# A change to a kernel

A Trainium2 kernel in raw Bass. Each change is traced through the code before it is run; then its result is given, and at the end why.

## The inputs

From the reference program:

~~~python
D_MODEL = 1024
BATCH = 1
SEQ = 512
DEPTH = 1
DEC_BATCH = 8
DEC_SEQ = 1
PAST_LEN = 512
PAGE_SIZE = 128
D_MIX = D_MODEL
H_A = 6
DK_A = 64
DV_A = 64
CHUNK_A = 64
H_B = 6
DK_B = 32
DV_B = 64
H_C = 4
DH_C = 64
DILATED_PAIRS = ((128, 1), (512, 4), (2048, 16))
QB_C = 128
QB_B = 128
N_GROUPS = 4
EXPERTS_PER_GROUP = 4
N_EXPERTS = N_GROUPS * EXPERTS_PER_GROUP
TOP_K_IN_GROUP = 2
D_FF_E = 512
PLE_DIM = 256
RMS_EPS = 1e-6
MASK_VALUE = -1e30
COL_SIZES = (H_A * DK_A, H_A * DK_A, H_A * DV_A, H_A * DV_A,
             H_B * 2 * DK_B, H_B * 2 * DK_B, H_B * DV_B,
             H_C * DH_C, H_C * DH_C, H_C * DH_C,
             H_C * DH_C, H_C * DH_C, H_C * DH_C,
             H_C * DH_C, H_C * DH_C, H_C * DH_C)
N_IN = 2 * H_A * DK_A + 2 * H_A * DV_A + 2 * H_B * 2 * DK_B + H_B * DV_B + 3 * len(DILATED_PAIRS) * H_C * DH_C
kernel_name = 'hybrid_hgrn2_diffattn_dilated_hmoe_step'
~~~

The reference program's inputs, by name, type and shape:

~~~text
x_prompt: float32 [1, 512, 1024]
x_sample: float32 [8, 1, 1024]
state_hgrn: float32 [1, 8, 6, 64, 64]
cache_k_diff: float32 [1, 40, 128, 6, 2, 32]
cache_v_diff: float32 [1, 40, 128, 6, 64]
cache_win128: float32 [1, 8, 128, 2, 4, 64]
cache_win512: float32 [1, 8, 512, 2, 4, 64]
cache_win2048: float32 [1, 8, 512, 2, 4, 64]
page_table: int32 [8, 4]
p_prompt: float32 [1, 1, 512, 256]
p_sample: float32 [1, 8, 1, 256]
norm_mix: float32 [1, 1024]
w_in: float32 [1, 1024, 4992]
hgrn_lb_logits: float32 [1, 384]
hgrn_norm: float32 [1, 64]
diff_lambda: float32 [1, 4, 32]
diff_norm: float32 [1, 64]
w_out: float32 [1, 1024, 1024]
norm_ffn: float32 [1, 1024]
router_group_w: float32 [1, 1024, 4]
router_group_b: float32 [1, 4]
router_expert_w: float32 [1, 1024, 16]
router_expert_b: float32 [1, 16]
moe_w_gate: float32 [1, 16, 1024, 512]
moe_w_up: float32 [1, 16, 1024, 512]
moe_w_down: float32 [1, 16, 512, 1024]
norm_ple: float32 [1, 1024]
ple_w_gate: float32 [1, 1024, 1024]
ple_w_proj: float32 [1, 256, 1024]
norm_final: float32 [1024]
~~~

## The kernel

This version passes the check below. Parts that the changes do not touch are left out, as marked.

~~~python
import numpy as np
import concourse.bass as bass
from concourse import mybir
from contextlib import ExitStack
F32 = mybir.dt.float32
BF16 = mybir.dt.bfloat16
I32 = mybir.dt.int32
U8 = mybir.dt.uint8
ALU = mybir.AluOpType
ACT = mybir.ActivationFunctionType
AX = mybir.AxisListType
P = 128
D = 1024
DC = D // P
SEQ = 512
NT = SEQ // P
NS = 8
NTOK = SEQ + NS
N_IN = 4992
SLAB = 384
# ... lines 21 to 24 left out
HA = HB = 6
HC = 4
# ... lines 27 to 39 left out
CAPW = FF * DC * 2 + D * FC
# ... lines 41 to 51 left out
PART = 2
PE_STEPS = ("lev_mm", "kt", "h_out", "h_state", "dst_v", "dst_o")
# ... lines 54 to 61 stand in the diff
        col = s * SLAB
        if s < 7:
            kinds = ("FM", "FM", "TM", "TM", "FM", "FM", "TM")[s]
            if kinds == "FM":
                units += [("FM", s, c * P, P, (s, c)) for c in range(3)]
            else:
                units += [("TM", s, 0, SLAB, (s, i)) for i in range(NT)]
        else:
            g, half = divmod(col - C_COL, 768)
            if half == 0:
                units += [("FM", s, c * P, P, (7 + g, c)) for c in range(3)]
            else:
                units += [("FM", s, 0, P, (7 + g, 3))]
                units += [("TM", s, P, 2 * P, (7 + g, i)) for i in range(NT)]
        units.append(("SM", s, 0, SLAB, None))
        units[-1], units[-2] = units[-2], units[-1]
    out = []
    for n, un in enumerate(units):
        out.append(un)
        if n and units[n - 1][0] == "SM":
            out.append(("SS", units[n - 1][1], 0, SLAB, None))
    if out[-1][0] == "SM":
        out.append(("SS", out[-1][1], 0, SLAB, None))
    return out
def unit_marks(units):
    last = {sl: max(u for u in range(len(units)) if units[u][1] == sl and units[u][0] != "SS") for sl in range(NSLAB)}
    summed = {units[u][1]: u for u in range(len(units)) if units[u][0] == "SS"}
    return last, summed
# ... lines 90 to 95 left out
def schedule(units):
    last, summed = unit_marks(units)
    steps, todo = [], [(u, c, c + PART) for u, un in enumerate(units) for c in ((0,) if un[0] == "SS" else range(0, DC, PART))]
    def project_one():
        u, c0, c1 = todo.pop(0)
        steps.append(("proj", u, c0, c1))
        at = ORDER.index(units[u][1])
        if u == last[units[u][1]] and c1 == DC and at + 2 < NSLAB:
            steps.append(("slab", at + 2))
            if at < 8:
                steps.extend([("copy", 1 + x, at) for x in range(2)])
            elif at < 10:
                steps.extend([("copy", 0, 4 * (at - 8) + x) for x in range(4)])
    def project(upto):
        while todo and todo[0][0] <= upto:
            project_one()
    def weave(seq, share):
        owed = 0
# ... lines 114 to 122 left out
    steps.append(("samp_t",))
    project(last[1] + 2)
    steps.append(("act_fn",))
    project(last[1] + 4)
    steps.append(("log_f",))
    project(max(last[2], summed[2]))
    steps.append(("state_in",))
# ... lines 130 to 132 left out
    h.append(("lev_d", 0))
    for i in range(NT):
        h += [("io_a", i), ("lev_mm", i, 0), ("io_b", i)]
        for l in range(1, LEVELS + 1):
            j = i * LEVELS + l - 1
            if j + 1 < nlev:
                h.append(("lev_d", j + 1))
            h += [("lev_q", j), ("lev_cp", i, l - 1), ("lev_mm", i, l)]
            if l == 3:
                h.append(("kt", i))
# ... lines 143 to 145 left out
    steps.append(("state_out",))
    project(last[6])
    nd = NT * HB
    d = []
    for n in range(nd + 2):
        if n < nd:
            d.append(("d_s", n))
        if 1 <= n <= nd:
            d.append(("d_t", n - 1))
        if n >= 2:
            d.append(("d_pv", n - 2))
    c = []
    nc_ = 4 * NT
    for n in range(nc_ + 2):
        if n < nc_:
            c.append(("c_s", n))
        if 1 <= n <= nc_:
# ... lines 163 to 177 stand in the diff
            at_q = k + Q_LAG
            steps += [("q_out",), ("cached", 0, 0), ("cached", 1, 0)]
        if at_q is not None and keys and k >= at_q:
            b = keys[0][1]
# ... lines 182 to 215 stand in the diff
        def sb(name, shape, dt=F32):
# ... lines 217 to 222 left out
        EXPERT = sb("EXPERT", [P, 2 * CAPW])
        slab = [EXPERT[:, k * DC * SLAB:(k + 1) * DC * SLAB].rearrange("p (c n) -> p c n", c=DC) for k in range(2)]
        at0 = 2 * DC * SLAB
        cF = EXPERT[:, at0:at0 + 12 * SEQ].rearrange("p (g q t) -> p g q t", g=NG, q=4)
        at0 += 12 * SEQ
        iT = EXPERT[:, at0:at0 + NT * SLAB].rearrange("p (i n) -> p i n", i=NT)
        at0 += NT * SLAB
        gT = EXPERT[:, at0:at0 + (NT + 1) * SLAB].rearrange("p (i n) -> p i n", i=NT + 1)
        at0 += (NT + 1) * SLAB
        bvT = EXPERT[:, at0:at0 + NT * SLAB].rearrange("p (i n) -> p i n", i=NT)
        at0 += NT * SLAB
        cvT = EXPERT[:, at0:at0 + NT * NG * 256].rearrange("p (g i n) -> p g i n", g=NG, i=NT)
        at0 += NT * NG * 256
        stS = EXPERT[:, at0:at0 + NS * SLAB // 2].rearrange("p (b c v) -> p b c v", b=NS, c=3)
        at0 += NS * SLAB // 2
        kdil = [EXPERT[:, at0 + k * NG * 256:at0 + (k + 1) * NG * 256].rearrange("p (g n) -> p g n", g=NG)
                for k in range(2)]
        at0 += 2 * NG * 256
        S = EXPERT[:, at0:at0 + SLAB].rearrange("p (c n) -> p c n", c=3)
        at0 += SLAB
        blk = EXPERT[:, at0:at0 + P]
        at0 += P
        Sadd = EXPERT[:, at0:at0 + SLAB].rearrange("p (c n) -> p c n", c=3)
        at0 += SLAB
        xS = EXPERT[:, at0:at0 + DC * 32].rearrange("p (c t) -> p c t", c=DC)
# ... lines 248 to 250 left out
        XM = sb("XM", [P, NT + 1, D])
# ... lines 252 to 256 left out
        dF_ = sb("dF", [P, 6 * SEQ])
        dF = dF_[:].rearrange("p (a c t) -> p a c t", a=2, c=3)
        rw = sb("rw", [P, DC, 20])
        rbias = sb("rbias", [P, 20])
        wk = sb("wk", [P, 2, 3 * SEQ])
        work, work2 = wk[:, 0], wk[:, 1]
        PT = sb("PT", [P, 2, SEQ])
# ... lines 264 to 276 left out
        ps = ctx.enter_context(nc.psum_tensor("ps", [P, 8, 512], F32))
# ... lines 278 to 290 left out
        one_col = small[:, 400:416]
        sel4 = small[:, 184:192]
# ... lines 293 to 299 stand in the diff
        k0 = 2 * PAGES * SLAB
        st0 = 2 * DC * SLAB + 12 * SEQ + 2 * NT * SLAB + (NT + 1) * SLAB + NT * NG * 256
        qrep = [aF_[:, k0:k0 + NQ], EXPERT[:, st0:st0 + NQ]]
        SC = aF_[:, k0 + NQ:k0 + NQ + 96].rearrange("p (g r) -> p g r", g=NG)
        SD = EXPERT[:, 2 * DC * SLAB + 12 * SEQ + 1152:2 * DC * SLAB + 12 * SEQ + 1536].rearrange("p (j r) -> p j r", j=PAGES)
# ... lines 305 to 307 left out
        assert k0 + PAST + 1 + NDIL + NG <= 9 * NTOK - 2 * SLAB
# ... lines 309 to 315 stand in the diff
        mB = ds[0:96, 16:24]
# ... lines 317 to 331 left out
        names = """act_seq dve_seq pool_seq cload nload consts rstd_ok xn_ok xt_pe xt_ok gain_pe gain_ok unit_pe unit_ok outs
# ... lines 333 to 335 left out
            kr_pe kr_ok  stload kused bq_ok q_st dec_row pv_pe pv_ok dec_pe row_ok
            ot_pe dec_done vb_pe kv_ok s_new s_o_pe s_o_ok
            ro_sq ro_e ro_ok mt_pe mt_ok woload woload_last wo_pe hres_ok n2_e u_ok u_st ut_pe ut_ok rl_pe  rt_e gexp
# ... lines 339 to 341 left out
        S_ = {n: sem(n) for n in names}
        xload = [sem(f"xload{i}") for i in range(NT + 1)]
        slabload = [sem(f"slabload{k}") for k in range(2)]
        kr_out = [sem(f"kr_out{k}") for k in range(2)]
# ... lines 346 to 350 left out
        W = [EXPERT[:, k * CAPW:(k + 1) * CAPW] for k in range(2)]
# ... lines 352 to 359 stand in the diff
        xg = [aflat[:, k * D:(k + 1) * D] for k in range(2)]
        xgT = [aflat[:, (2 + k) * D:(3 + k) * D].rearrange("p (c t) -> p c t", c=DC) for k in range(2)]
        hb = [dflat[:, k * FF:(k + 1) * FF] for k in range(2)]
        hT = [dflat[:, (2 + k) * FF:(3 + k) * FF].rearrange("p (c t) -> p c t", c=FC) for k in range(2)]
        yb_ = [wflat[:, k * D:(k + 1) * D] for k in range(2)]
        Ub = [wflat[:, k * D:(k + 1) * D] for k in range(3)]
        RT = [aflat[:, k * D:(k + 1) * D].rearrange("p (c t) -> p c t", c=DC) for k in range(4)]
        u2d = dram("u2d", [NTOK, D])
        q_d = dram("q_d", [NS, NQ])
        Yd = dram("Yd", [MAXT * P, D])
# ... lines 370 to 404 left out
        ple_ = EXPERT[:, 0:DC * D].rearrange("p (c n) -> p c n", c=DC)
        nfin = EXPERT[:, DC * D:(DC + 1) * D]
        q0 = CAPW
        hnT = [EXPERT[:, q0 + k * D:q0 + (k + 1) * D].rearrange("p (c t) -> p c t", c=DC) for k in range(2)]
        q0 += 2 * D
        sig = [EXPERT[:, q0 + k * D:q0 + (k + 1) * D] for k in range(2)]
        z0 = CAPW + 2 * DC * FF
        plp_ = EXPERT[:, z0:z0 + PC * D].rearrange("p (c n) -> p c n", c=PC)
        z0 += PC * D
        prow = [EXPERT[:, z0 + k * PLE:z0 + (k + 1) * PLE] for k in range(T5)]
        z0 += T5 * PLE
        pTt = [EXPERT[:, z0 + k * PLE:z0 + (k + 1) * PLE].rearrange("p (c t) -> p c t", c=PC) for k in range(2)]
        assert z0 + 2 * PLE <= at0 - DC * 32
        xflat = xT[:].rearrange("p c t -> p (c t)")
        pproj = [xflat[:, k * D:(k + 1) * D] for k in range(NT)] + [samp_[:, N_IN - D:N_IN]]
        assert off[0] <= N_IN - D
        PTf = PT[:].rearrange("p a n -> p (a n)")
        ybuf = [[aflat[:, k * D:(k + 1) * D] for k in range(2)], [aflat[:, (2 + k) * D:(3 + k) * D] for k in range(2)]]
        UNITS = projection_units()
        NU = len(UNITS)
        LASTU, SUMU = unit_marks(UNITS)
# ... lines 426 to 428 left out
        PART0_LAST = max(SUMU[sl] for sl in range(NSLAB) if sl not in LATER)
# ... lines 430 to 432 left out
        CW = 256 + 2 * HC
        assert NT * CW <= DC * NTOK - NS * SLAB
        resid = xflat0[:, 0:NT * CW].rearrange("p (r n) -> p r n", r=NT)
        res_d = dram("res_d", [SEQ, CW])
# ... lines 437 to 441 left out
        MT_BANK = [2, 4, 2, 4, 0]
# ... lines 443 to 448 stand in the diff
        def f2(ap, n):
# ... lines 450 to 453 left out
        def _(sp):
# ... lines 455 to 463 left out
            def load_slab(at):
                if at >= 2:
                    sp.wait_ge(S_["unit_pe"], 1 + LASTU[ORDER[at - 2]])
# ... lines 467 to 487 left out
            def q_out():
                sp.wait_ge(S_["unit_ok"], SUMU[11] + 1)
# ... lines 490 to 496 left out
            def cached(b, kv):
# ... lines 498 to 500 left out
                elif kv == 1 and b < 2:
                    sp.wait_ge(S_["kused"], NS - 1 + b)
                elif kv == 1:
# ... lines 504 to 515 left out
                if kv == 0:
                    sp.dma_start(qrep[buf], q_d[b:b + 1, :].to_broadcast([P, NQ])).then_inc(ld, 16)
# ... lines 518 to 524 stand in the diff
                    c = C_COL + g * 768 + 256
                    out(o["win_sample"][g][0, :, WIN[g] - 1].rearrange("b k h d -> b (k h d)"), samp[:, c:c + 512])
                for i in range(NT):
                    out(o["v_diff_prompt"][0, 0, i * P:(i + 1) * P].rearrange("t h d -> t (h d)"), bvT[:, i])
                    for g in range(NG):
                        lo = i * P - (SEQ - WIN[g])
                        if lo >= 0:
                            rows_ = (o["win_prompt"][g][0, 0, lo:lo + P, 1].rearrange("t h d -> t (h d)") if g == 0 else
                                     o["win_prompt"][g][0, 0, :, 1].rearrange("(s r) h d -> r s (h d)", r=4)[i])
                            out(rows_, cvT[:, g, i])
            does = dict(slab=load_slab, copy=copy, state_in=state_in, state_out=state_out, q_out=q_out, cached=cached,
                        outputs=outputs)
            for step, *arg in STEPS:
                if step in does:
                    does[step](*arg)
# ... lines 540 to 548 stand in the diff
                sp.dma_start(XM[0:tile_rows(i), i, :], src).then_inc(xload[i], 16)
            sp.wait_ge(S_["outs"], 16 * n_out)
            wsrc = dict(wg=a["moe_w_gate"][0].rearrange("e (c p) n -> p (e c) n", p=P),
                        wu=a["moe_w_up"][0].rearrange("e (c p) n -> p (e c) n", p=P),
                        wd=a["moe_w_down"][0].rearrange("e (c p) n -> p (e c) n", p=P))
# ... lines 554 to 559 stand in the diff
                sp.dma_start(prow[i][0:tile_rows(i), :], src).then_inc(S_["pload"], 16)
            for k in ("wg", "wu"):
                sp.dma_start(wdst[k][1], wsrc[k][:, nch[k]:2 * nch[k]]).then_inc(wload[k][1], 16)
            for i in range(NT + 1):
                sp.wait_ge(S_["u_ok"], i + 1)
                sp.dma_start(u2d[i * P:i * P + tile_rows(i), :], Ub[i % 3][0:tile_rows(i), :]).then_inc(S_["u_st"], 16)
# ... lines 566 to 583 left out
            sp.dma_start(nfin, a["norm_final"].rearrange("(o n) -> o n", o=1).to_broadcast([P, D])).then_inc(S_["pleload"], 16)
# ... lines 585 to 590 left out
            sp.wait_ge(kr_out[0], KR_ALL[0])
            sp.wait_ge(kr_out[1], KR_ALL[1])
# ... lines 593 to 595 left out
        def _(pool):
# ... lines 597 to 641 left out
            pool.wait_ge(S_["dec_done"], 1)
# ... lines 643 to 690 left out
        def _(act):
# ... lines 692 to 720 left out
            def proj(u, k0, k1):
# ... lines 722 to 749 left out
                s.activation(dst, src, ACT.Copy, scale=scale).then_inc(S_["unit_ok"], 1)
            def samp_t():
                act.wait_ge(S_["samp_t_pe"], 1)
                s.activation(aF[:, 0:2, :, SEQ:NTOK].rearrange("p a c t -> p (a c) t"),
                             ps[:, 2, 0:48].rearrange("p (a t) -> p a t", a=6), ACT.Copy).then_inc(S_["samp_t_ok"], 1)
            def act_fn():
                act.wait_ge(S_["samp_t_ok"], 1)
                act.wait_ge(S_["unit_ok"], LASTU[1] + 1)
# ... lines 758 to 768 left out
            def gate_fn():
# ... lines 770 to 785 left out
            def kt(i):
# ... lines 787 to 790 left out
                s.activation(PT[:, 0, 0:SLAB], ps[:, 7, 0:SLAB], ACT.Copy).then_inc(S_["kt_ok"], 1)
            def h_out(i):
                act.wait_ge(S_["h_out_pe"], i + 1)
                s.activation(XM[:, i, 0:SLAB].rearrange("p (c e v) -> p c e v", c=3, e=2),
                             ps[:, 6, 0:SLAB].rearrange("p (c e v) -> p c e v", c=3, e=2),
                             ACT.Copy).then_inc(S_["h_out_ok"], 1)
# ... lines 797 to 808 left out
            def d_t(n):
# ... lines 810 to 813 left out
                s.activation(PT[:, n % 2, 0:K], ps[:, 6, 0:K], ACT.Copy).then_inc(S_["d_t_ok"], 1)
            def d_pv(n):
                i, h = divmod(n, HB)
                if h == HB - 1:
                    act.wait_ge(S_["d_o_pe"], n + 1)
                    s.activation(XM[:, i, SLAB:2 * SLAB], ps[:, 7, 0:SLAB], ACT.Copy).then_inc(S_["d_o_ok"], 1)
            def stats(n):
# ... lines 821 to 823 left out
                return bst[:, x, 2 * c:2 * c + 2], bst[:, x, HC + 2 * c:HC + 2 * c + 2]
            def c_s(n):
                K = unit_keys(n) * P
                act.wait_ge(S_["c_max"], n + 1)
                if n < 2:
                    act.wait_ge(S_["d_t_pe"], NT * HB)
# ... lines 830 to 832 left out
                for e in range(2):
                    last = s.activation(wk[:, n % 2, e * 2 * P:e * 2 * P + K], ps[:, 2 + 2 * (n % 2) + e, 0:K], ACT.Exp,
                                        bias=nm[:, e:e + 1], accum_out=dn[:, e:e + 1])
                last.then_inc(S_["c_exp"], 1)
            def c_t(n):
# ... lines 838 to 841 left out
                else:
                    act.wait_ge(S_["d_o_pe"], NT * HB)
                s.activation(PT[:, n % 2, 0:N], ps[:, 6, 0:N], ACT.Copy).then_inc(S_["c_t_ok"], 1)
            def c_pv(n):
                kind, x, c = CU[n]
                if kind == "res" and c == 1:
                    act.wait_ge(S_["c_o_pe"], n + 1)
                    s.activation(resid[:, x, 0:256], ps[:, 7, 0:256],
                                 ACT.Copy).then_inc(S_["res_ok"], 1)
                    act.wait_ge(S_["res_ok"], x + 1)
                    act.dma_start(res_d.rearrange("(s r) n -> r s n", r=4)[x], resid[:, x]).then_inc(S_["res_st"], 16)
                    if x == NT - 1:
                        act.wait_ge(S_["res_st"], 16 * NT)
                        back_ = res_d.rearrange("(i p) n -> p i n", p=P)
                        act.dma_start(XM[:, 0:NT, 2 * SLAB:D], back_[:, :, 0:256]).then_inc(S_["res_ld"], 16)
                        act.dma_start(resn, back_[:, :, 256:CW]).then_inc(S_["res_ld"], 16)
                if kind == "band" and c == 1:
                    act.wait_ge(S_["mg_d"], x + 1)
                    g_ = mgw[x % 2]
                    s.activation(g_[:, 0:2 * HC], g_[:, 0:2 * HC], ACT.Exp).then_inc(S_["mg_e"], 1)
            def krows(u):
                i, groups = KU[u]
# ... lines 864 to 881 stand in the diff
                s.activation(RC, RC, ACT.Exp, bias=st32[:, 0:1], accum_out=st32[:, 1:2]).then_inc(S_["row_exp"], 1)
            def dst_v(b):
                if b == 0:
                    act.wait_ge(S_["h_st_ok"], NT)
                    act.wait_ge(S_["h_out_pe"], NT)
                    s.activation(fex, bF[:, :, SEQ:NTOK], ACT.Exp).then_inc(S_["row_exp"], 1)
            def ro(i):
# ... lines 889 to 892 left out
            def mt(i):
                r = tile_rows(i)
                act.wait_ge(S_["mt_pe"], i + 1)
                s.activation(xT[:, :, i * P:i * P + r] if i < NT else xS[:, :, 0:NS],
                             ps[:, MT_BANK[i]:MT_BANK[i] + 2, :].rearrange("p b (c t) -> p (b c) t", c=4)[:, :, 0:r],
                             ACT.Copy).then_inc(S_["mt_ok"], 1)
            does = dict(proj=proj, samp_t=samp_t, act_fn=act_fn, log_f=log_f, gate_fn=gate_fn, lev_q=lev_q, io_a=io_a, kt=kt, h_out=h_out, d_s=d_s,
                        d_t=d_t, d_pv=d_pv, c_s=c_s, c_t=c_t, c_pv=c_pv, krows=krows, dec_soft=dec_soft, dst_v=dst_v,
                        ro=ro, mt=mt)
# ... lines 902 to 904 left out
            mt(NT)
            def inv_rms(i, sem_name):
# ... lines 907 to 909 left out
                seq(s.activation(ssq[0:r, i:i + 1], ssq[0:r, i:i + 1], ACT.Ln, bias=epsc[0:r, :], scale=1.0 / D))
                s.activation(rstd[0:r, i:i + 1], ssq[0:r, i:i + 1], ACT.Exp, scale=-0.5).then_inc(S_[sem_name], 1)
            def sample_parts(bank, count):
                act.wait_ge(S_["sp_pe"], count)
                s.activation(PTf, ps[:, bank:bank + 2, :].rearrange("p b n -> p (b n)"),
                             ACT.Copy).then_inc(S_["sp_cp"], 1)
# ... lines 916 to 920 left out
            def pcolumns(i):
# ... lines 922 to 925 left out
                s.activation(pTt[i % 2][:, :, 0:r], ps[:, 2 + i % 2, 0:2 * P].rearrange("p (c t) -> p c t", c=PC)[:, :, 0:r],
                             ACT.Copy).then_inc(S_["pp_c"], 1)
            def pproducts(i):
                r = tile_rows(i)
                act.wait_ge(S_["pp_m"], i + 1)
                s.activation(pproj[i][0:r], ps[0:r, 4 + 2 * (i % 2):6 + 2 * (i % 2), :].rearrange("p b n -> p (b n)"),
                             ACT.Copy).then_inc(S_["pp_o"], 1)
# ... lines 933 to 954 left out
            def back(j1, j, b, n_st):
                act.wait_ge(S_["ht_pe"], j1)
                s.activation(dflat[:, (2 + b) * FF:(3 + b) * FF], ps[:, 2 + 2 * b, :], ACT.Copy).then_inc(S_["ht_ok"], 1)
# ... lines 958 to 960 left out
                s.activation(yb_[b][:, 0:FF], ps[:, 6, :], ACT.Copy).then_inc(S_["ya_ok"], 1)
# ... lines 962 to 1001 left out
        def _(dve):
# ... lines 1003 to 1027 left out
            v.tensor_copy(xS[:, :, 0:NS], xT[:, :, SEQ:NTOK]).then_inc(S_["xt_ok"], 1)
# ... lines 1029 to 1088 left out
            def gate_fn():
                dve.wait_ge(S_["unit_ok"], max(LASTU[3], SUMU[3]) + 1)
# ... lines 1091 to 1151 left out
            def h_state(i):
# ... lines 1153 to 1160 left out
                else:
                    dve.wait_ge(S_["consts"], 5)
# ... lines 1163 to 1168 stand in the diff
                    dve.wait_ge(S_["d_exp"], n - 1)
# ... lines 1170 to 1175 stand in the diff
                W = wk[:, n % 2, :]
# ... lines 1177 to 1179 left out
                v.scalar_tensor_tensor(out=W[:, 0:K], in0=W[:, SEQ:SEQ + K], scalar=r[:, 1:2], in1=W[:, 0:K],
# ... lines 1181 to 1188 left out
            def c_pv(n):
# ... lines 1190 to 1197 left out
                both = g_[:, 0:2 * HC].rearrange("p (a h) -> p a h", a=2)
                top, tot = g_[:, 8:12], g_[:, 12:16]
                seq(v.tensor_tensor(top, resn[:, x, 0:HC], bst[:, x, 0:HC], ALU.min))
                v.tensor_tensor(g_[:, 0:HC], top, bst[:, x, 0:HC], ALU.subtract)
                v.tensor_tensor(g_[:, HC:2 * HC], top, resn[:, x, 0:HC], ALU.subtract).then_inc(S_["mg_d"], 1)
                dve.wait_ge(S_["mg_e"], x + 1)
                v.tensor_tensor(g_[:, 16:20], g_[:, 0:HC], bst[:, x, HC:2 * HC], ALU.mult)
                seq(v.tensor_tensor(tot, g_[:, HC:2 * HC], resn[:, x, HC:2 * HC], ALU.mult))
                seq(v.tensor_tensor(tot, tot, g_[:, 16:20], ALU.add))
                seq(v.reciprocal(tot, tot))
                seq(v.tensor_tensor(both, both, tot.unsqueeze(1).to_broadcast([P, 2, HC]), ALU.mult))
                out = XM[:, x, 2 * SLAB:D]
                seq(v.tensor_tensor(out.rearrange("p (h d) -> p h d", h=HC), out.rearrange("p (h d) -> p h d", h=HC),
                                    f2(g_[:, HC:2 * HC], 64), ALU.mult))
                dve.wait_ge(S_["c_o_pe"], n + 1)
                for h in range(HC):
# ... lines 1214 to 1216 left out
                                                  op0=ALU.mult, op1=ALU.add)
# ... lines 1218 to 1224 stand in the diff
                seq(v.tensor_reduce(mC, ident[0:32, 0:32].rearrange("p (b r) -> p b r", b=NS), AX.X, ALU.add))
# ... lines 1226 to 1236 left out
                for g in range(NG):
                    last = v.tensor_tensor(MC[:, g], snc[:, g].unsqueeze(1).to_broadcast([NS, NS, HC]),
                                           f2(ident[0:NS, 0:NS], HC), ALU.mult)
# ... lines 1240 to 1248 left out
            def dec_soft():
# ... lines 1250 to 1256 left out
            def dec_norm():
# ... lines 1258 to 1267 left out
            def dec_wt():
                dve.wait_ge(S_["bq_ok"], NS + 1)
                dve.wait_ge(S_["dec_pe"], 2)
                for j in range(PAGES):
                    v.tensor_reduce(ADz[:, j, :, 0:HB],
                                    ps[:, 0, j * 96:(j + 1) * 96].rearrange("p (b h m) -> p b h m", b=NS, m=2), AX.X, ALU.add)
                for g in range(NG):
                    r = (P, P, 32)[g]
                    v.tensor_copy(ACz[0:r, g, :, 0:HC], ps[0:r, 1, 32 * g:32 * g + 32].rearrange("p (b h) -> p b h", b=NS))
                v.tensor_reduce(anew[:, 0:6], ps[0:NS, 1, 128:140].rearrange("p (h m) -> p h m", m=2), AX.X, ALU.add)
                v.tensor_copy(anew[:, 8:20], ps[0:NS, 1, 144:156]).then_inc(S_["dec_row"], 1)
            def dec_v(u):
# ... lines 1280 to 1286 stand in the diff
                    v.tensor_tensor(prodD[:, b].rearrange("p (h d) -> p h d", h=HB),
                                    ps[:, 0, 0:SLAB].rearrange("p (h d) -> p h d", h=HB),
                                    f2(sel4[:, 0:HB], 64), ALU.mult).then_inc(S_["pv_ok"], 1)
            def dst_v(b):
# ... lines 1291 to 1295 left out
                for e in range(2):
                    h = slice(64 * e, 64 * e + 64)
                    last = v.tensor_tensor(stK[h, b], vb[h, :, e],
                                           f2(kF[h, :, SEQ + b], 64), ALU.mult)
                last.then_inc(S_["kv_ok"], 1)
            def dst_new():
# ... lines 1302 to 1307 left out
                seq(v.tensor_tensor(Qz, id8.rearrange("p (b e) -> p b e", b=NS).unsqueeze(1).to_broadcast([P, 3, NS, NS]),
                                    qF[:, :, SEQ:NTOK].unsqueeze(3).to_broadcast([P, 3, NS, NS]), ALU.mult))
# ... lines 1310 to 1316 left out
            def dec_out():
                dve.wait_ge(S_["ot_pe"], 2)
                md = dcst[:, 0:SLAB].rearrange("p (h d) -> p h d", h=HB)
                seq(v.tensor_tensor(md, samp[:, 6 * SLAB:7 * SLAB].rearrange("p (h d) -> p h d", h=HB),
                                    f2(anew[:, 0:6], 64), ALU.mult))
                seq(v.tensor_tensor(XM[0:NS, NT, SLAB:2 * SLAB], dcst[:, 0:SLAB], ps[0:NS, 0, 0:SLAB], ALU.add))
                out = XM[0:NS, NT, 2 * SLAB:D]
# ... lines 1324 to 1331 left out
                ins.then_inc(S_["dec_done"], 1)
                dve.wait_ge(S_["dec_done"], 1)
            def ro(i):
# ... lines 1335 to 1365 left out
            does = dict(act_fn=act_fn, log_f=log_f, gate_fn=gate_fn, lev_d=lev_d, lev_q=lev_q, lev_cp=lev_cp, io_a=io_a, io_b=io_b, h_state=h_state,
                        d_s=d_s, d_t=d_t, c_s=c_s, c_pv=c_pv, dec_new=dec_new, dec_q=dec_q, dec_soft=dec_soft, dec_norm=dec_norm, gate_mul=gate_mul,
                        dec_wt=dec_wt, dec_v=dec_v, dst_v=dst_v, dst_new=dst_new, dst_o=dst_o, dec_out=dec_out, ro=ro)
# ... lines 1369 to 1371 left out
            for i in range(T5):
# ... lines 1373 to 1379 left out
                if i >= 3:
# ... lines 1381 to 1388 stand in the diff
                if i >= 4:
# ... lines 1390 to 1478 left out
            def yhalf(j1, b, n_st):
# ... lines 1480 to 1482 left out
                v.tensor_copy(yb_[b][:, FF:D], ps[:, 7, :]).then_inc(S_["yb_ok"], 1)
# ... lines 1484 to 1533 left out
        def _(pe):
# ... lines 1535 to 1548 left out
            def proj(u, k0, k1):
# ... lines 1550 to 1554 left out
                if k0 == 0 and u >= 2:
                    pe.wait_ge(S_["unit_ok"], u if kind == "SS" and UNITS[u - 1][0] == "SM" else u - 1)
                for c in range(k0, k1):
# ... lines 1558 to 1560 left out
                    elif kind == "TM":
                        i = at[1]
                        rows_ = cols(xT[:, c, 0:SEQ])[:, i] if at[0] > 7 else xT[:, c, i * P:(i + 1) * P]
# ... lines 1564 to 1572 left out
            def samp_t():
                pe.wait_ge(S_["unit_ok"], SUMU[1] + 1)
# ... lines 1575 to 1622 left out
            def d_s(n):
                i, h = divmod(n, HB)
                K = (i + 1) * P
                if n == 0:
                    pe.wait_ge(S_["unit_ok"], LASTU[6] + 1)
# ... lines 1628 to 1640 left out
            def d_t(n):
                i = n // HB
# ... lines 1643 to 1647 left out
                for k in range(i + 1):
                    last = t.transpose(ps[:, 6, k * P:(k + 1) * P], wk[:, n % 2, k * P:(k + 1) * P], ident[:])
                last.then_inc(S_["d_t_pe"], 1)
            def d_pv(n):
                i, h = divmod(n, HB)
# ... lines 1653 to 1661 left out
                last.then_inc(S_["d_o_pe"], 1)
            def c_s(n):
# ... lines 1664 to 1670 stand in the diff
                own = slice(x * P, (x + 1) * P)
# ... lines 1672 to 1681 left out
            def c_t(n):
# ... lines 1683 to 1685 left out
                else:
                    pe.wait_ge(S_["d_t_ok"], NT * HB)
                nk = unit_keys(n)
                for e in range(2):
                    for k in range(nk):
                        last = t.transpose(ps[:, 6, (e * nk + k) * P:(e * nk + k + 1) * P],
                                           wk[:, n % 2, e * 2 * P + k * P:e * 2 * P + (k + 1) * P], ident[:])
                last.then_inc(S_["c_t_pe"], 1)
            def c_pv(n):
# ... lines 1695 to 1698 left out
                elif c == 0 and kind == "res":
                    pe.wait_ge(S_["res_ok"], x)
                elif c == 0 and x == 0:
                    pe.wait_ge(S_["res_ok"], NT)
                elif c == 0:
# ... lines 1704 to 1713 left out
            def krows(u):
# ... lines 1715 to 1720 stand in the diff
                    blocks = [dF[:, 1, c, i * P:(i + 1) * P] for c in range(3)]
# ... lines 1722 to 1725 left out
                last.then_inc(S_["kr_pe"], 1)
            def dec_soft():
                pe.wait_ge(S_["kused"], NS)
                pe.wait_ge(S_["dec_row"], 1)
                pe.wait_ge(S_["unit_ok"], NU)
# ... lines 1731 to 1737 left out
                    last = t.matmul(ps[0:32, 1, 321 + g:322 + g], MC[:, g].rearrange("p b h -> p (b h)"), ones[0:NS, 0:1],
                                    start=True, stop=True)
# ... lines 1740 to 1746 stand in the diff
                t.transpose(ps[:, 1, 32:64], RC[:, P:2 * P], ident[0:32, 0:32])
                t.transpose(ps[0:32, 1, 64:96], RC[:, 2 * P:2 * P + 32], ident[0:32, 0:32])
# ... lines 1749 to 1752 left out
            def dst_v(b):
# ... lines 1754 to 1756 left out
                elif b >= 2:
# ... lines 1758 to 1769 left out
            def dec_v(u):
# ... lines 1771 to 1773 left out
                else:
                    pe.wait_ge(S_["pv_ok"], u - 1)
# ... lines 1776 to 1786 left out
            def dec_out():
                pe.wait_ge(S_["pv_ok"], 2 * NS)
                for b in range(NS):
                    last = t.matmul(ps[0:NS, 0, 0:SLAB], one_col[:, NS - b:2 * NS - b], prodD[:, b],
# ... lines 1791 to 1797 stand in the diff
                r = tile_rows(i)
# ... lines 1799 to 1803 left out
                elif i == NT:
                    pe.wait_ge(S_["dec_done"], 1)
                elif i >= 2:
# ... lines 1807 to 1812 left out
            does = dict(proj=proj, samp_t=samp_t, lev_mm=lev_mm, kt=kt, h_out=h_out, h_state=h_state, d_s=d_s,
                        d_t=d_t, d_pv=d_pv, c_s=c_s, c_t=c_t, c_pv=c_pv, krows=krows, dec_soft=dec_soft,
                        dec_wt=dec_wt, dst_v=dst_v, dst_o=dst_o, dec_v=dec_v, dec_out=dec_out, mt=mt)
# ... lines 1816 to 1823 left out
            pe.wait_ge(S_["woload"], 16)
# ... lines 1825 to 1835 left out
            def wout(i):
# ... lines 1837 to 1839 left out
                    pe.wait_ge(S_["hres_ok"], i - 1)
# ... lines 1841 to 1848 stand in the diff
                last.then_inc(S_["wo_pe"], 1)
# ... lines 1850 to 1862 left out
            mt(NT)
# ... lines 1864 to 2032 left out
~~~

## The check

Each version is built for the chip and then run in the instruction-level simulator with its race detector on. The run must end, and the outputs must be finite and agree with the reference within bounds. A version can fail by a data race, a semaphore race, a deadlock, NaN or inf, wrong values, a read of memory that it has not written, or a refusal by the build. The simulator fills memory that was never written with NaN and refuses most reads of bytes that still belong to an earlier tile.

## Change 1, to the kernel above

~~~diff
--- before.py
+++ after.py
@@ -54,8 +54,10 @@
 H_SHARE = 1.6
 D_SHARE = 1.8
 ORDER = (0, 1, 2, 4, 5, 6, 7, 9, 11, 8, 10, 12, 3)
-Q_LAG, Q_EVERY = 7, 4
+Q_LAG, Q_EVERY = 11, 5
 C_PACE = dict(dec_wt=3, dec_v=2)
+KR_EARLY = 4
+RO_EVERY = 10
 def projection_units():
     units = []
     for s in ORDER:
@@ -163,15 +165,17 @@
             c.append(("c_t", n - 1))
         if n >= 2:
             c.append(("c_pv", n - 2))
-    side = [("dec_soft",)] + [("krows", u) for u in range(3)] + [("dec_norm",)]
-    side += [("krows", u) for u in range(3, len(key_row_units()))] + [("dec_wt",)]
+    n_kr = len(key_row_units())
+    side = [("dec_soft",), ("krows", 0), ("dec_norm",)] + [("krows", u) for u in range(1, KR_EARLY)] + [("dec_wt",)]
     side += [("dec_v", u) for u in range(2 * NS)] + [("dec_out",)]
     keys, at_q = [("dec_q", b) for b in range(NS)], None
+    fresh = True
+    stop = len(units)
     owed = 0
     for k, st in enumerate(d):
         steps.append(st)
         owed += D_SHARE
-        while todo and owed >= 1:
+        while todo and todo[0][0] < stop and owed >= 1:
             project_one()
             owed -= 1
         if at_q is None and todo[0][0] > summed[11]:
@@ -182,34 +186,50 @@
             steps.append(keys.pop(0))
             steps.append(("cached", b + 2, 0) if b + 2 < NS else ("cached", b + 2 - NS, 1))
             at_q = k + Q_EVERY
-    project(len(units))
+        if fresh and (not todo or todo[0][0] > summed[12]):
+            fresh = False
+            steps.append(("dec_new",))
+    project(stop - 1)
     for _, b in keys:
         steps += [("dec_q", b), ("cached", b + 2, 0) if b + 2 < NS else ("cached", b + 2 - NS, 1)]
-    steps += [("gate_fn",), ("dec_new",), ("outputs",)]
-    free = 0
+    if fresh:
+        steps.append(("dec_new",))
+    free, ro, n_ro, owed, open_ = 0, 0, 0, 0, True
     for k, st in enumerate(c):
         steps.append(st)
-        if k == 4:
+        if todo:
+            project_one()
+        if open_ and not todo:
+            open_ = False
+            steps += [("gate_fn",), ("outputs",)]
+            free, ro = k + 1, k + 4
+            continue
+        if not todo and k == ro:
             steps.append(("gate_mul",))
-        if side and k >= free:
+        if not todo and k > ro and (k - ro) % RO_EVERY == 2 and (k - ro) // RO_EVERY < NT:
+            steps.append(("ro", (k - ro) // RO_EVERY))
+            n_ro += 1
+        if side and not todo and k >= free:
             steps.append(side.pop(0))
             kind = steps[-1]
             if kind[0] == "dec_v" and kind[1] % 2 and kind[1] // 2 + 2 < NS:
                 steps.append(("cached", kind[1] // 2 + 2, 1))
             free = k + C_PACE.get(kind[0], 1)
-        if k % 12 == 8 and k // 12 < NT:
-            steps.append(("ro", k // 12))
     for kind in side:
         steps.append(kind)
         if kind[0] == "dec_v" and kind[1] % 2 and kind[1] // 2 + 2 < NS:
             steps.append(("cached", kind[1] // 2 + 2, 1))
-    steps += [("ro", NT)] + [("mt", i) for i in range(NT)]
-    return steps
+    steps += [("ro", i) for i in range(n_ro, NT)]
+    late = [("krows", u) for u in range(KR_EARLY, n_kr)]
+    for i in range(NT):
+        steps += [("mt", i)] + late[:1]
+        late = late[1:]
+    return steps + late + [("ro", NT)]
 def key_row_units():
     out = []
     for i in range(NT):
-        out += [(i, None), (i, (1, 2))]
-    return out + [(NT - 1, (0,))]
+        out.append((i, (1, 2)))
+    return out + [(i, None) for i in range(NT)] + [(NT - 1, (0,))]
 def hybrid_kernel(nc, a, o):
     ctx = ExitStack()
     with ctx:
@@ -293,7 +313,6 @@
         NDIL = 2 * P + 32
         stK = work2.rearrange("p (b c v) -> p b c v", b=NS, c=3)
         part = [kdil[0].rearrange("p g n -> p (g n)")[:, 0:SLAB], work[:, 2 * SEQ:2 * SEQ + SLAB]]
-        kst = [wk[:, k, 2 * SEQ:3 * SEQ] for k in range(2)]
         kpage = [aF_[:, k * PAGES * SLAB:(k + 1) * PAGES * SLAB].rearrange("p (j n) -> p j n", j=PAGES)
                  for k in range(2)]
         NQ = SLAB + NG * 256
@@ -309,7 +328,9 @@
         ADz = EXPERT[:, st0:st0 + PAGES * NS * 32].rearrange("p (j b r) -> p j b r", j=PAGES, b=NS)
         z1 = st0 + NS * SLAB // 2 + 2 * NG * 256
         ACz = EXPERT[:, z1:z1 + NG * NS * 32].rearrange("p (g b r) -> p g b r", g=NG, b=NS)
-        prodC = dF_[0:96, 0:NS * 256].rearrange("p (b n) -> p b n", b=NS)
+        kst = [[wk[:, k, 2 * SEQ:3 * SEQ] for k in range(2)], [EXPERT[:, z1 + k * SLAB:z1 + (k + 1) * SLAB] for k in range(2)]]
+        prodC = [dF_[0:96, b * 256:(b + 1) * 256] for b in range(6)]
+        prodC += [EXPERT[0:96, 5 * D + k * 256:5 * D + (k + 1) * 256] for k in range(2)]
         prodD = xT[:].rearrange("p c t -> p (c t)")[:, DC * NTOK - NS * SLAB:].rearrange("p (b n) -> p b n", b=NS)
         ds = EXPERT[:, 2 * DC * SLAB + 12 * SEQ:2 * DC * SLAB + 12 * SEQ + NT * SLAB]
         hms = ds[0:96, 0:12]
@@ -352,8 +373,8 @@
         wg_ = [w[:, 0:DC * FF].rearrange("p (c n) -> p c n", c=DC) for w in W]
         wu_ = [w[:, DC * FF:2 * DC * FF].rearrange("p (c n) -> p c n", c=DC) for w in W]
         wd_ = [w[:, 2 * DC * FF:].rearrange("p (c n) -> p c n", c=FC) for w in W]
-        WO_LATE = (8 * D, 10 * D)
-        wout_ = [EXPERT[:, x:x + D] for x in [c * D for c in range(6)] + list(WO_LATE)]
+        WO_NOW = 5
+        wout_ = [EXPERT[:, x * D:(x + 1) * D] for x in (0, 1, 2, 3, 4, 8, 9, 10)]
         aflat = aF_[:]
         dflat = dF_[:]
         wflat = wk[:].rearrange("p a n -> p (a n)")
@@ -443,6 +464,7 @@
         KU = key_row_units()
         KR_DMAS = [len(gs_ or (0,)) for _, gs_ in KU]
         KR_ALL = [16 * sum(KR_DMAS[k::2]) for k in range(2)]
+        KR_FIRST = [16 * sum(KR_DMAS[k:KR_EARLY:2]) for k in range(2)]
         KPER = 2 * PAGES // 2 + NG
         Q_STORES = 16 * 10
         block = ctx.enter_context(nc.Block())
@@ -518,7 +540,7 @@
             def outputs():
                 sp.wait_ge(S_["unit_ok"], NU)
                 wo = a["w_out"][0].rearrange("(c p) n -> p c n", p=P)
-                sp.dma_start(EXPERT[:, 0:6 * D].rearrange("p (c n) -> p c n", c=6), wo[:, 0:6]).then_inc(S_["woload"], 16)
+                sp.dma_start(EXPERT[:, 0:WO_NOW * D].rearrange("p (c n) -> p c n", c=WO_NOW), wo[:, 0:WO_NOW]).then_inc(S_["woload"], 16)
                 out(o["k_diff_sample"].rearrange("l b t h m d -> (l b t) (h m d)"), samp[:, 5 * SLAB:6 * SLAB])
                 out(o["v_diff_sample"].rearrange("l b t h d -> (l b t) (h d)"), samp[:, 6 * SLAB:7 * SLAB])
                 for g in range(NG):
@@ -540,9 +562,9 @@
             n_out = outs[0]
             wo = a["w_out"][0].rearrange("(c p) n -> p c n", p=P)
             sp.wait_ge(S_["c_s_pe"], NCU // 2)
-            sp.wait_ge(S_["kr_pe"], len(KU))
-            for k in range(2):
-                sp.dma_start(wout_[6 + k], wo[:, 6 + k]).then_inc(S_["woload_last"], 16)
+            sp.wait_ge(S_["kr_pe"], KR_EARLY)
+            for c in range(WO_NOW, DC):
+                sp.dma_start(wout_[c], wo[:, c]).then_inc(S_["woload_last"], 16)
             for i in range(NT + 1):
                 src = a["x_prompt"][0, i * P:(i + 1) * P, :] if i < NT else a["x_sample"].rearrange("b t d -> (b t) d")
                 sp.wait_ge(S_["mt_pe"], i + 1)
@@ -554,6 +576,8 @@
             nch = dict(wg=DC, wu=DC, wd=FC)
             wdst = dict(wg=wg_, wu=wu_, wd=wd_)
             sp.wait_ge(S_["ro_ok"], NT + 1)
+            sp.wait_ge(kr_out[0], KR_ALL[0])
+            sp.wait_ge(kr_out[1], KR_ALL[1])
             sp.dma_start(plp_, a["ple_w_proj"][0].rearrange("(c p) n -> p c n", p=P)).then_inc(S_["pload"], 16)
             for i in range(T5):
                 src = a["p_prompt"][0, 0, i * P:(i + 1) * P, :] if i < NT else a["p_sample"][0].rearrange("b t d -> (b t) d")
@@ -864,18 +888,21 @@
                 act.wait_ge(S_["kr_pe"], u + 1)
                 if u >= 2:
                     act.wait_ge(kr_out[u % 2], 16 * sum(KR_DMAS[u % 2:u:2]))
+                if u == KR_EARLY:
+                    act.wait_ge(S_["ot_pe"], 2)
+                stage = kst[u >= KR_EARLY][u % 2]
                 w = SLAB if groups is None else 256 * len(groups)
-                s.activation(kst[u % 2][:, 0:w], ps[:, u % 2, 0:w], ACT.Copy).then_inc(S_["kr_ok"], 1)
+                s.activation(stage[:, 0:w], ps[:, u % 2, 0:w], ACT.Copy).then_inc(S_["kr_ok"], 1)
                 act.wait_ge(S_["kr_ok"], u + 1)
                 if groups is None:
                     act.dma_start(o["k_diff_prompt"][0, 0, i * P:(i + 1) * P].rearrange("t h m d -> t (h m d)"),
-                                  kst[u % 2][:, 0:SLAB]).then_inc(kr_out[u % 2], 16)
+                                  stage[:, 0:SLAB]).then_inc(kr_out[u % 2], 16)
                     return
                 for k, g in enumerate(groups):
                     lo = i * P - (SEQ - WIN[g])
                     rows_ = (o["win_prompt"][g][0, 0, lo:lo + P, 0].rearrange("t h d -> t (h d)") if g == 0 else
                              o["win_prompt"][g][0, 0, :, 0].rearrange("(s r) h d -> r s (h d)", r=4)[i])
-                    act.dma_start(rows_, kst[u % 2][:, 256 * k:256 * (k + 1)]).then_inc(kr_out[u % 2], 16)
+                    act.dma_start(rows_, stage[:, 256 * k:256 * (k + 1)]).then_inc(kr_out[u % 2], 16)
             def dec_soft():
                 act.wait_ge(S_["row_ok"], 1)
                 s.activation(RD, RD, ACT.Exp, bias=st96[:, 0:1], accum_out=st96[:, 1:2])
@@ -1163,6 +1190,8 @@
                     v.tensor_tensor(S, src, bm, ALU.mult).then_inc(S_["h_st_ok"], 1)
                 dve.wait_ge(S_["h_st_ok"], i + 1)
             def d_s(n):
+                if n:
+                    weigh(n - 1)
                 K = (n // HB + 1) * P
                 dve.wait_ge(S_["d_s_pe"], n + 1)
                 if n >= 2:
@@ -1170,6 +1199,9 @@
                 v.tensor_reduce(negm[:, 2 * (n % 2):2 * (n % 2) + 2], ps[:, 2 + 2 * (n % 2):4 + 2 * (n % 2), 0:K],
                                 AX.X, ALU.max, negate=True).then_inc(S_["d_max"], 1)
             def d_t(n):
+                if n == NT * HB - 1:
+                    weigh(n)
+            def weigh(n):
                 K = (n // HB + 1) * P
                 dve.wait_ge(S_["d_exp"], n + 1)
                 r = rec[:, 2 * (n % 2):2 * (n % 2) + 2]
@@ -1218,7 +1250,7 @@
                 last.then_inc(S_["c_o_ok"], 1)
             samp3 = samp[:, C_COL:].rearrange("b (g s n) -> b g s n", g=NG, s=3)
             def dec_new():
-                dve.wait_ge(S_["unit_ok"], NU)
+                dve.wait_ge(S_["unit_ok"], SUMU[12] + 1)
                 seq(v.tensor_reduce(hms, ident[0:96, 0:96].rearrange("p (b r) -> p r b", b=NS), AX.X, ALU.add))
                 seq(v.tensor_reduce(mB, ident[0:96, 0:96].rearrange("p (b r) -> p b r", b=NS), AX.X, ALU.add))
                 seq(v.tensor_reduce(hsel, ident[0:32, 0:32].rearrange("p (b r) -> p r b", b=NS), AX.X, ALU.add))
@@ -1280,7 +1312,7 @@
                 b, win = divmod(u, 2)
                 dve.wait_ge(S_["pv_pe"], u + 1)
                 if win:
-                    v.tensor_tensor(prodC[:, b].rearrange("p (h d) -> p h d", h=HC),
+                    v.tensor_tensor(prodC[b].rearrange("p (h d) -> p h d", h=HC),
                                     ps[0:96, 1, 0:256].rearrange("p (h d) -> p h d", h=HC),
                                     f2(sel4[0:96, 0:HC], 64), ALU.mult).then_inc(S_["pv_ok"], 1)
                 else:
@@ -1381,8 +1413,8 @@
                     dve.wait_ge(S_["u_st"], 16 * i)
                     dve.wait_ge(S_["ut_pe"], i - 2)
                 if i == 0:
-                    dve.wait_ge(kr_out[0], KR_ALL[0])
-                    dve.wait_ge(kr_out[1], KR_ALL[1])
+                    dve.wait_ge(kr_out[0], KR_FIRST[0])
+                    dve.wait_ge(kr_out[1], KR_FIRST[1])
                 v.tensor_scalar(Ub[i % 3][0:r, :], XM[0:r, i, :], rstd[0:r, i:i + 1], None,
                                 ALU.mult).then_inc(S_["u_ok"], 1)
                 dve.wait_ge(S_["ut_pe"], i + 1)
@@ -1664,7 +1696,7 @@
                 kind, x, c = CU[n]
                 K = unit_keys(n) * P
                 if n == 0:
-                    pe.wait_ge(S_["unit_ok"], NU)
+                    pe.wait_ge(S_["unit_ok"], max(LASTU[12], SUMU[12]) + 1)
                     pe.wait_ge(S_["d_exp"], NT * HB)
                 elif n >= 2:
                     pe.wait_ge(S_["c_exp"], n - 1)
@@ -1715,6 +1747,9 @@
                 i, groups = KU[u]
                 if u == 0:
                     pe.wait_ge(S_["row_ok"], 1)
+                elif u == KR_EARLY:
+                    pe.wait_ge(S_["pv_ok"], 2 * NS)
+                    pe.wait_ge(S_["dec_done"], 1)
                 elif u >= 2:
                     pe.wait_ge(S_["kr_ok"], u - 1)
                 if groups is None:
@@ -1740,7 +1775,7 @@
                 last.then_inc(S_["dec_pe"], 1)
             def dec_wt():
                 pe.wait_ge(S_["dec_row"], 2)
-                pe.wait_ge(S_["kr_ok"], len(KU))
+                pe.wait_ge(S_["kr_ok"], KR_EARLY)
                 for j in range(PAGES):
                     t.transpose(ps[:, 0, j * 96:(j + 1) * 96], RD[:, j * P:(j + 1) * P], ident[0:96, 0:96])
                 t.transpose(ps[:, 1, 0:32], RC[:, 0:P], ident[0:32, 0:32])
@@ -1791,7 +1826,7 @@
                                     start=(b == 0), stop=(b == NS - 1))
                 last.then_inc(S_["ot_pe"], 1)
                 for b in range(NS):
-                    last = t.matmul(ps[0:NS, 1, 0:256], one_col[0:96, NS - b:2 * NS - b], prodC[:, b],
+                    last = t.matmul(ps[0:NS, 1, 0:256], one_col[0:96, NS - b:2 * NS - b], prodC[b],
                                     start=(b == 0), stop=(b == NS - 1))
                 last.then_inc(S_["ot_pe"], 1)
             def mt(i):
@@ -1841,8 +1876,8 @@
                 if i == NT:
                     return sample_product(xS, wout_, 2)
                 for c in range(DC):
-                    if i == 0 and c == 6:
-                        pe.wait_ge(S_["woload_last"], 32)
+                    if i == 0 and c == WO_NOW:
+                        pe.wait_ge(S_["woload_last"], 16 * (DC - WO_NOW))
                     for hf in range(2):
                         last = t.matmul(ps[0:r, 2 + 2 * (i % 2) + hf, :], xT[:, c, i * P:i * P + r],
                                         wout_[c][:, hf * 512:(hf + 1) * 512], start=(c == 0), stop=(c == DC - 1))
~~~

### Trace

1. Hunks in order.
 - Constants: `Q_LAG, Q_EVERY`, `KR_EARLY = 4`, `RO_EVERY = 10`.
 - Scheduler: `side` holds only krows 0..3, `dec_new` can land inside the d loop, `gate_fn`/`outputs` go inside the c loop, late krows go among `mt`, and `("ro", NT)` is last.
 - `key_row_units`: group units first.
 - `kst` becomes two pairs; `prodC` becomes a list, six in dF and two in EXPERT.
 - `WO_NOW = 5` and new `wout_` places.
 - `KR_FIRST`; SP waits on `kr_pe` and `kr_out`.
 - ACT `krows`: stage choice and an `ot_pe` wait. DVE: `weigh` moved into `d_s`, `dec_new` waits earlier, the Ub wait is lower.
 - PE: `c_s`, `krows` and `dec_wt` waits; `woload_last` count.

2. Projections. Does anything remain for the c loop? `stop = len(units)`, and `project(stop - 1)` takes every u <= len-1, so `todo` is empty before c. At k=0, `open_` appends `gate_fn` and `outputs`, giving free=1 and ro=4. `gate_mul` falls at k=4. The list c has 16*3 = 48 entries, so `(k-4)%10==2` gives k=6,16,26,36 for ro 0..3, and n_ro=4. `range(4, NT)` adds none; ro(NT) follows. Every ro is issued once, in index order.

3. `weigh`. Does moving it ahead of the maximum form a cycle? At d_s(1), DVE runs weigh(0), which waits `d_exp` 1; that exp needs `d_max` 1, given by DVE in d_s(0). At n=12, weigh(11) needs `d_exp` 12, which needs `d_max` 12, given in d_s(11). The last, weigh(23), runs in d_t(23). PE d_t(n-1) comes after d_s(n) in the step list, so weigh(n-1) is issued earlier than it was. No cycle, and each n is weighed once.

4. `dec_new` early. Its visible writes go to `ds`, EXPERT 12288..13824, which is iT. Could HGRN still read iT? The unit awaited is SUMU[12], in the penultimate slab of ORDER, projected after `project(last[6])`, which follows the h steps. PE matmuls complete in program order, by the Trainium skill's TensorE page, so that `unit_ok` value implies h's matmuls are over. SD, in the same area, is already declared for the cached key work of the d phase. The samp columns for slabs 4 to 12 are summed by SUMU[12]; slab 3 is the gate. The rest of the `dec_new` buffers are in left-out lines.

5. `c_s` n=0 now waits only for slab 12. Slab 3 units may still be evacuated, but c_s uses banks 2..5 and its cF data comes from slabs 7..12. Decode's PE `dec_soft`, which uses banks 0 and 1, keeps `unit_ok` NU. The `outputs` DMA over slab memory also keeps `unit_ok` NU.

6. krows counts. KU has 9 units with DMAs [2,2,2,2,1,1,1,1,1]. KR_FIRST = 64, 64; KR_ALL = 112, 96. Can a late DMA satisfy DVE's wait of 64 early? ACT unit 4 first waits `kr_out[0]` >= 16*(2+2) = 64, and unit 5 waits `kr_out[1]` >= 64, so nothing later starts before 64 has fully landed. Units 6, 7 and 8 wait 80, 80 and 96. Each wait is met by one set of increments.

7. Banks of krows. Unit 0 waits `row_ok` 1 and writes bank 0, columns 0..511; `dec_norm` was formerly after units 0..2, so it cannot need those banks. Units 2 and 3 wait `kr_ok` 1 and 2. `dec_wt` waits `kr_ok` 4. Unit 4 enters bank 0 after `dec_done` 1, so DVE's read `ps[0:NS, 0, 0:SLAB]` has finished; unit 5 in bank 1 follows the same wait. Unit 8 waits `kr_ok` 7, before reusing unit 6's bank. `mt` 0..3 use banks 2 to 5.

8. mt(NT) writes banks 0 and 1. Could ACT still be copying units 7 and 8? PE's printed wait there is `dec_done`, which is too early by itself. However `("ro", NT)` follows krows 8 in the list, and ACT passes `act.wait_ge(S_["kr_ok"], u + 1)` with value 9 before its ro(NT) work; DVE's ro(NT) needs that ACT work. The tile mt(NT) transposes is what ro(NT) finishes. The `ro_ok` wait itself is in the left-out lines 1799 to 1803; with it, the order is transitive.

9. Could mt(0) need ro(NT), which now comes later? A wait on all five ro's inside mt(0) would hang, since ACT's ro(NT) stands behind its mt(0). The printed lines show only an NT case and `i >= 2`; nothing printed asks for that.

10. `prodC`. Six slots fill dF_ 0..1535; the key half that late units read, `dF[:, 1, ...]`, starts at 3*512 = 1536. No overlap, whereas the old eight slots ran to 2048. Slots 6 and 7 are EXPERT 5120..5631: old slab space, dead after `unit_ok` NU and above the wout load 0..5119. The first `wout_` place past that is 8192. DVE writes each after `pv_pe`, PE reads after `pv_ok` 16.

11. `wout_` 5..7 occupy 8192..11263, inside cF groups 1 and 2 (8192..12287). Readers are res `c_s` (c_s_pe of NCU//2) and units 0..3, the group (1,2) units; SP waits `kr_pe` 4. Unit 8 reads group 0, ending at 8192. The semaphore reaches 3*16 = 48, equal to `16 * (DC - WO_NOW)`.

12. Late `kst` at z1: st0 = 20352, z1 = 23424, two slots of 384 ending at 24192, exactly ACz's 768 columns. PE reads ACz in dec_v; ACT unit 4 waits `ot_pe` 2, after all dec_v products. Late widths are 384 or 256, so they fit. Next writers: prow spans 22528..23807, pTt spans 23808..24319 and W[1]'s wd spans 20480..24575. SP now waits both KR_ALL before plp_, prow and W[1]; these waits depend only on ACT DMAs issued before ro(NT), so no cycle. Ub covers the early staging in wk, which units 0..3 alone use, hence KR_FIRST suffices.

13. `mt` overwrites xT, where prodD lies from 1088. PE issues mt(0) after `dec_out`'s products, so they precede ACT's write through `mt_pe`. Late krows read dF and cF, not xT.

14. `gate_fn` now follows c_s(0). Its printed wait, `max(LASTU[3], SUMU[3]) + 1`, is met by projections issued before c. If its scratch lay in wk, c_s(0)'s exponentials would be at risk; the scratch lines are left out, and its natural place is gT.

15. Forecast: a pass. The riskiest new access is PE's mt(NT) into banks 0 and 1 after krows 7 and 8, closed by placing `("ro", NT)` after `late`. What remains open is unprinted: scratch of `gate_fn` and `dec_new`, and the exact waits in `mt`. A race would be the likeliest failure there.

Verdict before the run: it passes the check (chance of passing: 77 in 100).

### Result

The version passed the check. It also gave the right result on a Trainium2 chip.

## Why change 1 passed

A near version failed with a data race:

~~~text
RaceCondition: Single-core race (core 0)
WRITE(EXPERT) without proper synchronization with prior op READ(EXPERT) that updates kr_out0 to 112, but this WRITE only waited on kr_out0 >= 96. Both are SDMA packets (numbered per (queue, engine) ring, over the whole run, in the order their producers registered them): prior is packets on HWDGE queue of Activation (qActDynamicHW) engines 0,1,2,3,4,5,6,7,8,9,10,11,12,13,14,15 (#28 on engine 0); current is packets on HWDGE queue of SP (qSPDynamicHW) engines 0,1,2,3,4,5,6,7,8,9,10,11,12,13,14,15 (#208 on engine 0): different DMA queues, and nothing but a waited semaphore orders packets across qu [cut]
[cut]
~~~

From that version to this one (the hunks that bear on the fault; 10 others are left out):

~~~diff
--- before.py
+++ after.py
@@ -574,10 +577,10 @@
             wdst = dict(wg=wg_, wu=wu_, wd=wd_)
             sp.wait_ge(S_["ro_ok"], NT + 1)
+            sp.wait_ge(kr_out[0], KR_ALL[0])
+            sp.wait_ge(kr_out[1], KR_ALL[1])
             sp.dma_start(plp_, a["ple_w_proj"][0].rearrange("(c p) n -> p c n", p=P)).then_inc(S_["pload"], 16)
             for i in range(T5):
                 src = a["p_prompt"][0, 0, i * P:(i + 1) * P, :] if i < NT else a["p_sample"][0].rearrange("b t d -> (b t) d")
                 sp.dma_start(prow[i][0:tile_rows(i), :], src).then_inc(S_["pload"], 16)
-            sp.wait_ge(kr_out[0], KR_ALL[0])
-            sp.wait_ge(kr_out[1], KR_ALL[1])
             for k in ("wg", "wu"):
                 sp.dma_start(wdst[k][1], wsrc[k][:, nch[k]:2 * nch[k]]).then_inc(wload[k][1], 16)
~~~

The change moves the last five key-row units behind the decode work and stages them in EXPERT. `z1` is 23424, so slot 0 is 23424..23807 and slot 1 is 23808..24191. `prow` takes 22528..23807, which overlaps slot 0. The last unit, u=8, reads 256 columns of slot 0 (23424..23679), and its store raises `kr_out[0]` to 112.

`S_["ro_ok"]` does not cover that store. ACT's ro(NT) comes after it is issued, and the last value ACT has waited for is 96, in unit 8's `act.wait_ge(kr_out[u % 2], ...)` with 2+2+1+1 = 6 DMAs. That is the 96 in the message.

In the near version the two `KR_ALL` waits stood after the `prow` loads. The race is then an SP load writing what ACT's store still reads. The message does not name the line; likely it is `prow[3]` (23296..23551), since an 8-row `prow[4]` could not use 16 engines.

This version puts `sp.wait_ge(kr_out[0], KR_ALL[0])`, value 112, before the first of these loads. The rule, from the message and the DMA page: only a waited completion semaphore orders DMAs on different queues. The earlier passing kernel kept `kst` in `wk`, outside `prow`.

The trace in hindsight. The forecast was right. Step 12 decided it: it placed the late staging at 23424..24192 against `prow` at 22528..23807 and named both `KR_ALL` waits as the guard. The near run confirms exactly that hazard. Step 6's counts recompute: 64 and 64, then 112 and 96, with unit 8 waiting 96. 

The closing line ranked mt(NT) as the riskiest access, while the run that failed points to step 12. Steps 8, 9 and 14 rested partly on left-out lines, and step 14 guessed the place of `gate_fn`'s scratch. The pass shows no fault there in the simulator, though not which unseen line closes each. The chip run gave the right result as well.

To carry over. When a staging buffer moves into memory that later loads reuse, list every load whose columns overlap it, and check that the wait for the last store's full semaphore count stands before the first of them; a wait on the engine that issued the store does not count by itself, though it does where that engine had itself waited for that full count.
